# Moving the first tap of the FFN convolution from the Vector engine to the Scalar engine, with a new pair of semaphores

A Trainium2 kernel in raw Bass, reviewed for correctness before it was run.

## The reference

~~~python
import jax, jax.numpy as jnp
from jax import lax
import numpy as np
D_MODEL = 1024
BATCH = 1
SEQ = 512
DEPTH = 2
DEC_BATCH = 8
DEC_SEQ = 8
PAST_LEN = 4096
PAGE_SIZE = 128
POOL_WINDOWS = (2, 4, 8, 16)
POOL_GROUPS = 4
POOL_GW = D_MODEL // 16
POOL_W = POOL_GROUPS * POOL_GW
POOL_KEEP = max(POOL_WINDOWS) - 1
MLA_HEADS = 8
QK_NOPE = D_MODEL // 16
QK_ROPE = D_MODEL // 32
V_HEAD = D_MODEL // 16
Q_LORA = 3 * D_MODEL // 8
KV_LORA = D_MODEL // 4
ROPE_THETA = 10000.0
MLA_SCALE = (QK_NOPE + QK_ROPE) ** -0.5
Q_BLOCK = 128
GM_CHUNK = 128
GM_GROUPS = 4
GM_GC = D_MODEL // 16
GM_W = GM_GROUPS * GM_GC
D_FF = ((8 * D_MODEL // 3 + 255) // 256) * 256
CONV_W = 3
N_GATES = 3
IN_SIZES = (POOL_W, Q_LORA, KV_LORA, QK_ROPE, GM_W, GM_W, N_GATES * D_MODEL)
IN_COLS = sum(IN_SIZES)
IN_SPLITS = tuple(int(v) for v in np.cumsum(IN_SIZES)[:-1])
ALPHA = (2.0 * DEPTH) ** 0.25
BETA = (8.0 * DEPTH) ** -0.25
RMS_EPS = 1e-6
LN_EPS = 1e-5
kernel_name = "hybrid_pool_mla_gmlp_deepnorm_step"
def rmsnorm(x, g):
    xf = x.astype(jnp.float32)
    y = xf * lax.rsqrt(jnp.mean(xf * xf, axis=-1, keepdims=True) + RMS_EPS)
    return (y * g).astype(x.dtype)
def layernorm(x, g, b):
    xf = x.astype(jnp.float32)
    mu = jnp.mean(xf, axis=-1, keepdims=True)
    xc = xf - mu
    var = jnp.mean(xc * xc, axis=-1, keepdims=True)
    return (xc * lax.rsqrt(var + LN_EPS) * g + b).astype(x.dtype)
def rope(x, pos):
    half = x.shape[-1] // 2
    inv = ROPE_THETA ** (-jnp.arange(half, dtype=jnp.float32) / half)
    ang = pos.astype(jnp.float32)[:, None] * inv[None, :]
    cos = jnp.cos(ang)[:, None, :]
    sin = jnp.sin(ang)[:, None, :]
    x1 = x[..., :half].astype(jnp.float32)
    x2 = x[..., half:].astype(jnp.float32)
    return jnp.concatenate([x1 * cos - x2 * sin, x1 * sin + x2 * cos], axis=-1).astype(x.dtype)
def pool_mix(z_pre, z, pos, pool_w, pool_scale):
    B, T, _ = z.shape
    P = z_pre.shape[1]
    ext = jnp.concatenate([z_pre.astype(z.dtype), z], axis=1)
    ef = ext.astype(jnp.float32)
    c = jnp.pad(jnp.cumsum(ef, axis=1), ((0, 0), (1, 0), (0, 0)))
    means = []
    for gi, w in enumerate(POOL_WINDOWS):
        sl = slice(gi * POOL_GW, (gi + 1) * POOL_GW)
        s = c[:, P + 1:P + 1 + T, sl] - c[:, P + 1 - w:P + 1 - w + T, sl]
        cnt = jnp.minimum(pos + 1, w).astype(jnp.float32)[None, :, None]
        means.append(s / cnt)
    d = (jnp.concatenate(means, axis=-1) - ef[:, P:]).astype(z.dtype)
    d = d.reshape(B, T, POOL_GROUPS, POOL_GW)
    y = jnp.einsum("btgc,gcd->btgd", d, pool_w).reshape(B, T, POOL_W) * pool_scale
    return y, ext[:, -POOL_KEEP:]
def mla_attend(q_lat, q_pe, q_pos, ckv, kpe, k_pos):
    s = (jnp.einsum("bqhc,bkc->bhqk", q_lat, ckv, preferred_element_type=jnp.float32)
         + jnp.einsum("bqhr,bkr->bhqk", q_pe, kpe, preferred_element_type=jnp.float32)) * MLA_SCALE
    s = jnp.where(k_pos[None, None, None, :] <= q_pos[None, None, :, None], s, -jnp.inf)
    p = jax.nn.softmax(s, axis=-1).astype(ckv.dtype)
    return jnp.einsum("bhqk,bkc->bqhc", p, ckv)
def prompt_attend(q_lat, q_pe, ckv, kpe, pos):
    B, S = q_lat.shape[0], q_lat.shape[1]
    nb = S // Q_BLOCK
    qlb = q_lat.reshape(B, nb, Q_BLOCK, MLA_HEADS, KV_LORA).swapaxes(0, 1)
    qpb = q_pe.reshape(B, nb, Q_BLOCK, MLA_HEADS, QK_ROPE).swapaxes(0, 1)
    posb = pos.reshape(nb, Q_BLOCK)
    def blk(args):
        ql, qp, qpos = args
        return mla_attend(ql, qp, qpos, ckv, kpe, pos)
    o = lax.map(blk, (qlb, qpb, posb))
    return o.swapaxes(0, 1).reshape(B, S, MLA_HEADS, KV_LORA)
def sample_attend(q_lat, q_pe, ckv, kpe, q_pos, ckv_past, kpe_past):
    keys_c = jnp.concatenate([ckv_past.astype(ckv.dtype), ckv], axis=1)
    keys_r = jnp.concatenate([kpe_past.astype(kpe.dtype), kpe], axis=1)
    k_pos = jnp.arange(keys_c.shape[1], dtype=jnp.int32)
    return mla_attend(q_lat, q_pe, q_pos, keys_c, keys_r, k_pos)
def gmlp_mix(u, v, v_g, v_b, w_s, b_s):
    B, T, _ = u.shape
    vn = layernorm(v, v_g, v_b)
    L = min(T, GM_CHUNK)
    nc = T // L
    ws = jnp.tril(w_s[:, :L, :L])
    vc = vn.reshape(B, nc, L, GM_GROUPS, GM_GC)
    s = jnp.einsum("gts,bnsgc->bntgc", ws, vc) + b_s[:, :L].T[None, None, :, :, None]
    return u * s.reshape(B, T, GM_W), vn
def token_mixer(h, pos, pool_pre, attend, lw):
    B, T, _ = h.shape
    z = h @ lw["w_in"]
    a_in, cq, ckv, kr, u, v, g = jnp.split(z, IN_SPLITS, axis=-1)
    ya, pool_tail = pool_mix(pool_pre, a_in, pos, lw["pool_w"], lw["pool_scale"])
    ya = ya @ lw["w_pool_out"]
    cq = rmsnorm(cq, lw["q_norm_g"])
    q = (cq @ lw["w_uq"]).reshape(B, T, MLA_HEADS, QK_NOPE + QK_ROPE)
    q_pe = rope(q[..., QK_NOPE:], pos)
    q_lat = jnp.einsum("bthn,chn->bthc", q[..., :QK_NOPE], lw["w_uk"])
    ckv = rmsnorm(ckv, lw["kv_norm_g"])
    kpe = rope(kr[:, :, None, :], pos)[:, :, 0, :]
    o_lat = attend(q_lat, q_pe, ckv, kpe)
    yb = jnp.einsum("bthc,chv->bthv", o_lat, lw["w_uv"]).reshape(B, T, MLA_HEADS * V_HEAD)
    yb = yb @ lw["w_mla_out"]
    yc, v_rows = gmlp_mix(u, v, lw["v_norm_g"], lw["v_norm_b"], lw["w_spatial"], lw["b_spatial"])
    yc = yc @ lw["w_gmlp_out"]
    gates = jax.nn.sigmoid(g.reshape(B, T, N_GATES, D_MODEL).astype(jnp.float32)).astype(h.dtype)
    m = gates[:, :, 0] * ya + gates[:, :, 1] * yb + gates[:, :, 2] * yc
    return m @ lw["w_out"], (ckv, kpe, pool_tail, v_rows)
def conv_ffn(h, prefix, w_up, conv_w, conv_b, w_down):
    a = h @ w_up
    T = a.shape[1]
    ext = jnp.concatenate([prefix.astype(a.dtype), a], axis=1)
    c = conv_b + conv_w[0] * ext[:, 0:T]
    for k in range(1, CONV_W):
        c = c + conv_w[k] * ext[:, k:k + T]
    gate, up = jnp.split(c, 2, axis=-1)
    y = (jax.nn.silu(gate) * up) @ w_down
    return y, ext[:, -(CONV_W - 1):]
def setup_inputs(seed: int = 0) -> dict:
    key = jax.random.key(seed)
    ks = iter(jax.random.split(key, 40))
    f32 = jnp.float32
    n_pages = PAST_LEN // PAGE_SIZE
    n_used = DEC_BATCH * n_pages
    n_pool = n_used + n_used // 4
    def nrm(shape, scale):
        return jax.random.normal(next(ks), shape, f32) * scale
    def gain(shape):
        return 1.0 + 0.1 * jax.random.normal(next(ks), shape, f32)
    x_prompt = nrm((BATCH, SEQ, D_MODEL), 1.0)
    x_sample = nrm((DEC_BATCH, DEC_SEQ, D_MODEL), 1.0)
    cache_ckv = nrm((DEPTH, n_pool, PAGE_SIZE, KV_LORA), 1.0)
    cache_kpe = nrm((DEPTH, n_pool, PAGE_SIZE, QK_ROPE), 1.0)
    state_pool = nrm((DEPTH, DEC_BATCH, POOL_KEEP, POOL_W), 1.0)
    state_ffn = nrm((DEPTH, DEC_BATCH, CONV_W - 1, 2 * D_FF), 1.0)
    perm = jax.random.permutation(next(ks), n_pool)
    page_table = perm[:n_used].reshape(DEC_BATCH, n_pages).astype(jnp.int32)
    return {
        "x_prompt": x_prompt,
        "x_sample": x_sample,
        "cache_ckv": cache_ckv,
        "cache_kpe": cache_kpe,
        "state_pool": state_pool,
        "state_ffn": state_ffn,
        "page_table": page_table,
        "w_in": nrm((DEPTH, D_MODEL, IN_COLS), D_MODEL ** -0.5),
        "pool_w": nrm((DEPTH, POOL_GROUPS, POOL_GW, POOL_GW), POOL_GW ** -0.5),
        "pool_scale": gain((DEPTH, POOL_W)),
        "w_pool_out": nrm((DEPTH, POOL_W, D_MODEL), POOL_W ** -0.5),
        "q_norm_g": gain((DEPTH, Q_LORA)),
        "w_uq": nrm((DEPTH, Q_LORA, MLA_HEADS * (QK_NOPE + QK_ROPE)), Q_LORA ** -0.5),
        "kv_norm_g": gain((DEPTH, KV_LORA)),
        "w_uk": nrm((DEPTH, KV_LORA, MLA_HEADS, QK_NOPE), KV_LORA ** -0.5),
        "w_uv": nrm((DEPTH, KV_LORA, MLA_HEADS, V_HEAD), KV_LORA ** -0.5),
        "w_mla_out": nrm((DEPTH, MLA_HEADS * V_HEAD, D_MODEL), (MLA_HEADS * V_HEAD) ** -0.5),
        "v_norm_g": gain((DEPTH, GM_W)),
        "v_norm_b": nrm((DEPTH, GM_W), 0.02),
        "w_spatial": nrm((DEPTH, GM_GROUPS, GM_CHUNK, GM_CHUNK), GM_CHUNK ** -0.5),
        "b_spatial": gain((DEPTH, GM_GROUPS, GM_CHUNK)),
        "w_gmlp_out": nrm((DEPTH, GM_W, D_MODEL), GM_W ** -0.5),
        "w_out": nrm((DEPTH, D_MODEL, D_MODEL), BETA * D_MODEL ** -0.5),
        "ln1_g": gain((DEPTH, D_MODEL)),
        "ln1_b": nrm((DEPTH, D_MODEL), 0.02),
        "w_up": nrm((DEPTH, D_MODEL, 2 * D_FF), D_MODEL ** -0.5),
        "conv_w": nrm((DEPTH, CONV_W, 2 * D_FF), CONV_W ** -0.5),
        "conv_b": nrm((DEPTH, 2 * D_FF), 0.02),
        "w_down": nrm((DEPTH, D_FF, D_MODEL), BETA * D_FF ** -0.5),
        "ln2_g": gain((DEPTH, D_MODEL)),
        "ln2_b": nrm((DEPTH, D_MODEL), 0.02),
    }
def reference(x_prompt, x_sample, cache_ckv, cache_kpe, state_pool, state_ffn, page_table,
              w_in, pool_w, pool_scale, w_pool_out, q_norm_g, w_uq, kv_norm_g, w_uk, w_uv,
              w_mla_out, v_norm_g, v_norm_b, w_spatial, b_spatial, w_gmlp_out, w_out,
              ln1_g, ln1_b, w_up, conv_w, conv_b, w_down, ln2_g, ln2_b):
    B, S, _ = x_prompt.shape
    DB, T, _ = x_sample.shape
    ps = cache_ckv.shape[2]
    n_pages = page_table.shape[1]
    past = n_pages * ps
    pos_p = jnp.arange(S, dtype=jnp.int32)
    pos_s = past + jnp.arange(T, dtype=jnp.int32)
    xp, xs = x_prompt, x_sample
    ckv_p_l, kpe_p_l, ckv_s_l, kpe_s_l = [], [], [], []
    pool_p_l, pool_s_l, ffn_p_l, ffn_s_l, gv_s_l = [], [], [], [], []
    for l in range(DEPTH):
        lw = {"w_in": w_in[l], "pool_w": pool_w[l], "pool_scale": pool_scale[l],
              "w_pool_out": w_pool_out[l], "q_norm_g": q_norm_g[l], "w_uq": w_uq[l],
              "kv_norm_g": kv_norm_g[l], "w_uk": w_uk[l], "w_uv": w_uv[l],
              "w_mla_out": w_mla_out[l], "v_norm_g": v_norm_g[l], "v_norm_b": v_norm_b[l],
              "w_spatial": w_spatial[l], "b_spatial": b_spatial[l],
              "w_gmlp_out": w_gmlp_out[l], "w_out": w_out[l]}
        mix_p, (ckv_p, kpe_p, tail_p, _) = token_mixer(
            xp, pos_p, jnp.zeros((B, POOL_KEEP, POOL_W), xp.dtype),
            lambda ql, qp, c, k: prompt_attend(ql, qp, c, k, pos_p), lw)
        xp = layernorm(ALPHA * xp + mix_p, ln1_g[l], ln1_b[l])
        ffn_p, conv_tail_p = conv_ffn(xp, jnp.zeros((B, CONV_W - 1, 2 * D_FF), xp.dtype),
                                      w_up[l], conv_w[l], conv_b[l], w_down[l])
        xp = layernorm(ALPHA * xp + ffn_p, ln2_g[l], ln2_b[l])
        ckv_past = cache_ckv[l, page_table].reshape(DB, past, KV_LORA)
        kpe_past = cache_kpe[l, page_table].reshape(DB, past, QK_ROPE)
        mix_s, (ckv_s, kpe_s, tail_s, v_s) = token_mixer(
            xs, pos_s, state_pool[l],
            lambda ql, qp, c, k: sample_attend(ql, qp, c, k, pos_s, ckv_past, kpe_past), lw)
        xs = layernorm(ALPHA * xs + mix_s, ln1_g[l], ln1_b[l])
        ffn_s, conv_tail_s = conv_ffn(xs, state_ffn[l], w_up[l], conv_w[l], conv_b[l], w_down[l])
        xs = layernorm(ALPHA * xs + ffn_s, ln2_g[l], ln2_b[l])
        ckv_p_l.append(ckv_p)
        kpe_p_l.append(kpe_p)
        ckv_s_l.append(ckv_s)
        kpe_s_l.append(kpe_s)
        pool_p_l.append(tail_p)
        pool_s_l.append(tail_s)
        ffn_p_l.append(conv_tail_p)
        ffn_s_l.append(conv_tail_s)
        gv_s_l.append(v_s)
    n_new_pages = (B * S) // ps
    new_ckv_prompt = jnp.stack(ckv_p_l).reshape(DEPTH, n_new_pages, ps, KV_LORA)
    new_kpe_prompt = jnp.stack(kpe_p_l).reshape(DEPTH, n_new_pages, ps, QK_ROPE)
    new_ckv_sample = jnp.stack(ckv_s_l)
    new_kpe_sample = jnp.stack(kpe_s_l)
    new_pool_prompt = jnp.stack(pool_p_l)
    new_pool_sample = jnp.stack(pool_s_l)
    new_ffn_prompt = jnp.stack(ffn_p_l)
    new_ffn_sample = jnp.stack(ffn_s_l)
    new_gmlp_v_sample = jnp.stack(gv_s_l)
    return (xp, xs, new_ckv_prompt, new_kpe_prompt, new_ckv_sample, new_kpe_sample,
            new_pool_prompt, new_pool_sample, new_ffn_prompt, new_ffn_sample, new_gmlp_v_sample)
_drawn_inputs = setup_inputs
def setup_inputs(seed=0):
    import zlib
    import numpy as np
    out = dict(_drawn_inputs(seed))
    spreads = {}
    factors = {'cache_ckv': 8.0, 'cache_kpe': 8.0, 'q_norm_g': 8.0, 'v_norm_b': 3.007, 'conv_b': 6.681}
    for name, (base, spread) in spreads.items():
        noise = np.random.default_rng([zlib.crc32(name.encode()), seed]).standard_normal(out[name].shape)
        drawn = base * np.exp(spread * noise) if base else spread * noise
        out[name] = __import__('jax').numpy.asarray(drawn.astype(out[name].dtype))
    for name, factor in factors.items():
        out[name] = (out[name] * factor).astype(out[name].dtype)
    return out
~~~

## The kernel before

This version passed the check below.

Parts that the change does not touch are left out, as marked.

~~~python
from contextlib import ExitStack
import concourse.bass as bass
from concourse import mybir
F32 = mybir.dt.float32
F32R = mybir.dt.float32r
I32 = mybir.dt.int32
ALU = mybir.AluOpType
ACT = mybir.ActivationFunctionType
AX = mybir.AxisListType
P = 128
D = 1024
DT = D // P
SEQ = 512
DB, DS = 8, 8
NS = DB * DS
T = SEQ + NS
HT = T // 2
DEPTH = 2
PAGES = 32
WINDOWS = (2, 4, 8, 16)
KEEP = max(WINDOWS) - 1
HEADS, NOPE, ROPE, VH = 8, 64, 32, 64
QL, KL = 384, 256
QT, KT = QL // P, KL // P
FF = 2816
FT = FF // P
FH = FT // 2
SCALE = float((NOPE + ROPE) ** -0.5)
ALPHA = float((2.0 * DEPTH) ** 0.25)
RMS_EPS, LN_EPS = 1e-6, 1e-5
NEG = -1.0e30
# ... lines 32 to 34 left out
EXTP = KEEP + SEQ
EXTS = KEEP + DS
EXT = EXTP + DB * EXTS
CVP, CVS = 2 + SEQ, 2 + DS
CV = CVP + DB * CVS
GP = 2
NG = PAGES // GP
NQ = 4
NU2 = DB * NG // NQ
HP = P // 2
ROPE_AT = (0, 2, 1, 3)
ROW = 2 * KL + HP
KEYS_AT = ROW
FROW = ROW + 4 * P
W_IN, W_UQ, W_MIX, W_OUT, W_FFN = 0, 12, 14, 46, 54
W_HALF = 2 * FH + DT
NW = W_FFN + 2 * W_HALF
UW = FH * P
WSTEP = 128
IN_FIRST = (0, 1, 2, 3, 4, 10)
UP_FIRST = (0, 2, 4)
U_INA, U_IN, U_UQ, U_MIX, U_OUT, U_UPA = 0, 6, 18, 20, 52, 68
U_FFN, U_DOWN = (74, 104), (96, 126)
NU = 142
M_INA, M_IN, M_UQ, M_MIX, M_OUT, M_UPA = 0, 3, 9, 12, 36, 44
M_FFN, M_DOWN = (47, 62), (58, 73)
NM = 81
# ... lines 62 to 76 left out
RAW_OF = [_slots(u)[0] for u in range(NU)] * DEPTH
SPLIT_OF = [_slots(u)[1] for u in range(NU)] * DEPTH
LANDING = [RAW_OF[:u + 1].count(RAW_OF[u]) for u in range(DEPTH * NU)]
RAW_BEFORE = [max([v for v in range(u) if RAW_OF[v] == RAW_OF[u]], default=None) for u in range(DEPTH * NU)]
C_PS, C_QG, C_KG, C_VG, C_VB, C_1G, C_1B, C_2G, C_2B = 0, 2, 5, 7, 9, 11, 19, 27, 35
C_CW, C_CB = 43, 43 + 3 * 2 * FT
NPAR = C_CB + 2 * FT
N_STORES = 7
B_SP, B_WS, B_PW, B_BS, B_BD = 0, 2 * DB * KEEP, 2 * DB * KEEP + 512, 2 * DB * KEEP + 768, 2 * DB * KEEP + 1024
BRANCH_W = B_BD + 4 * NS
N_MEET = 1
CONST_COLS = [("ident", 128), ("rot", 128), ("cos", T), ("sin", T), ("triu", 128), ("cmask", 128),
              ("two_i", 64), ("bmask", 64), ("ones", 128), ("sel", 512), ("swap", 128),
              ("ramp", 32), ("invw", 2), ("maskn", 256), ("pmod", 1), ("rmask", 3)]
CONST_W = sum(n for _, n in CONST_COLS)
def build(nc, x_t, x_save, cache_wide, page_table, branch_in, w_uk, w_ukt, w_uv, state_ffn_t, params,
# ... lines 93 to 95 left out
    with ctx:
        TB = T * 4
# ... lines 98 to 116 left out
        X = at("X", [P, DT, T], F32, r_x)
        XS2 = at("XS2", [P, DT, 2, T], F32R, r_xs)
        XH, XL = XS2[:, :, 0, :], XS2[:, :, 1, :]
        LSQ = at("LS2", [P, DT, 2, T], F32, r_xs)[:, :, 1, :]
        Z = at("Z", [P, 10, T], F32, r_z)
        CQH = at("CQH", [P, QT, T], F32R, r_xs)
        CQL = at("CQL", [P, QT, T], F32R, r_xs + 3 * TB)
        QR = at("QR", [P, 2, T], F32, r_xs + 6 * TB)
        ROT = at("ROT", [P, 3, T], F32, r_xs + 8 * TB)
        QNH = at("QNH", [P, 4, T], F32R, r_m)
        QNL = at("QNL", [P, 4, T], F32R, r_m + 4 * TB)
        QPE = at("QPE", [P, 2, T], F32, r_m + 8 * TB)
        KPF = at("KPF", [P, T], F32, r_m + 10 * TB)
        o = r_m + 11 * TB
        QS = at("QS", [P, 4, NS], F32, o); o += 4 * NS * 4
        CKS = at("CKS", [P, KT, NS], F32, o); o += KT * NS * 4
        VN = at("VN", [NS, KL], F32, o); o += KL * 4
        CKH = at("CKH", [P, KT, T], F32R, o); o += KT * TB
        CKL = at("CKL", [P, KT, T], F32R, o); o += KT * TB
        QSPZ1 = at("QSPZ1", [P, 512], F32, o); o += 2048
        assert o <= r_m + 17 * TB
        OAC = at("OAC", [P, DB, KL], F32, r_m + 17 * TB)
        o = r_m
        SQ = at("SQ", [P, 3, T], F32, o); o += 3 * TB
        T2 = at("T2", [P, 2, EXT], F32, o); o += 2 * EXT * 4
        RS = at("RS", [P, 3, T], F32, o); o += 3 * TB
        VT = at("VT", [P, 5, 256], F32, o); o += 5120
        WST = at("WST", [P, 4, P], F32, o); o += 2048
        BDW = at("BDW", [NS, 4, NS], F32, o); o += 1024
        T1 = at("T1", [P, 2, EXT], F32, o); o += 2 * EXT * 4
        EX = at("EX", [P, 2, EXT], F32, o); o += 2 * EXT * 4
        o = max(o, r_m + 17 * TB)
        BRI = at("BRI", [P, BRANCH_W], F32, o); o += BRANCH_W * 4
        assert o <= r_m + 2 * FH * TB
        SQV = at("SQV", [P, 2, T], F32, o); o += 2 * TB
        assert o <= r_m + 2 * FH * TB
        DD = at("DD", [P, 2, T], F32, r_t)
        YA = at("YA", [P, 2, T], F32, r_y)
        YC = at("YC", [P, 2, T], F32, r_y + 2 * TB)
        YL = at("YL", [P, 4, T], F32R, r_y)
        OLS = at("OLS", [P, KT, 512], F32, r_m)
        WUK2 = at("WUK2", [P, KT, 512], F32, r_q)
        WUKT = at("WUKT", [P, 4, KL], F32, r_q + 4096)
        KNH = at("KNH", [P, 4, SEQ], F32R, r_q)
        QSF = at("QSF", [P, KT, 512], F32, r_q + 8192)
        QSPZ0 = at("QSPZ0", [P, 512], F32, r_q + 12288)
        WUV = at("WUV", [P, KT, 512], F32, r_q + 14336)
        QSP = (QSPZ0, QSPZ1)
        RAW = [at(f"RAW{n}", [P, NQ, FROW], F32, o) for n, o in
# ... lines 166 to 168 left out
        KNL = at("KNL", [P, 4, SEQ], F32R, o); o += 8192
        PP = at("PP", [P, 2, SEQ], F32, o); o += 4096
        QSR = at("QSR", [P, KT, 512], F32, o); o += 4096
# ... lines 172 to 174 left out
        PT = at("PT", [P, 4, P], F32, o); o += 2048
        assert o <= r_z + 11 * TB
        DG = at("DG", [P, DB, NS], F32, r_t)
        PRB = at("PRB", [P, 512], F32, r_t)
        o = r_t + 2048
        NMX = at("NMX", [P, DB, 5], F32, o); o += DB * 5 * 4
        SU = at("SU", [P, DB, 4], F32, o); o += DB * 16
        AL = at("AL", [P, DB, 4], F32, o); o += DB * 16
        LR = at("LR", [P, DB], F32, o); o += DB * 4
        MXI = at("MXI", [P, 4], F32, o); o += 16
        SUI = at("SUI", [P, 4], F32, o); o += 16
        CMB = at("CMB", [P, 2, DB], F32, o); o += 2 * DB * 4
        CDF = at("CDF", [P, 2, DB], F32, o); o += 2 * DB * 4
        CEX = at("CEX", [P, 2, DB], F32, o); o += 2 * DB * 4
        CWT = at("CWT", [P, 2, DB], F32, o); o += 2 * DB * 4
        VT8 = at("VT8", [P, 4, 512], F32, r_m + 11 * TB + (4 + KT) * NS * 4 + KL * 4)
        WUKH = at("WUKH", [P, KT, 512], F32R, r_z)
        WUKL = at("WUKL", [P, KT, 512], F32R, r_z + 6 * TB)
        WUVL = at("WUVL", [P, KT, 512], F32R, r_z + 4096)
        WUVH = at("WUVH", [P, KT, 512], F32R, r_z + 8 * TB)
        MAX = at("MAX", [P, 2, 16, 2], F32, r_t + 4096)
        SUM = at("SUM", [P, 2, 16, 2], F32, r_t + 4096 + 256)
        YBH = at("YBH", [P, 4, T], F32R, r_z)
        YBL = at("YBL", [P, 4, T], F32R, r_z + 4 * TB)
        SIG = at("SIG", [P, 3, T], F32, r_z + 8 * TB)
        YH = at("YH", [P, 4, T], F32R, r_q)
        MX = at("MX", [P, T], F32, r_q + 4 * TB)
        MT = at("MT", [P, T], F32, r_q + 5 * TB)
        MH = at("MH", [P, DT, T], F32R, r_m)
        ML = at("ML", [P, DT, T], F32R, r_m + DT * TB)
        XS = at("XS", [P, T], F32, r_q)
        RN = at("RN", [P, T], F32, r_q + TB)
        SS = at("SS", [P, T], F32, r_q + 2 * TB)
        SFT = at("SFT", [P, 2 * FT, 16], F32, r_z + 22528)
        o = r_z
        EB = at("EB", [P, 2, CV], F32, o); o += 2 * CV * 4
        CC = at("CC", [P, 2, CV], F32, o); o += 2 * CV * 4
        SL = at("SL", [P, CV], F32, o); o += CV * 4
        HX = at("HX", [P, T], F32, o); o += TB
        STASH = at("STASH", [P, 6, HT], F32, o); o += 6 * HT * 4
        assert o <= r_z + 22528
        TAIL = at("TAIL", [P, 2 * FH, 18], F32, r_t)
        HH = at("HH", [P, FH, T], F32R, r_m)
        HL = at("HL", [P, FH, T], F32R, r_m + FH * TB)
        WS = [at(f"WS{n}", [P, UW if n in (0, 1, 5, 6) else D], F32, o) for n, o in
              enumerate((r_w, r_w + 3 * UW * 4, r_m + 16 * TB, r_m + 16 * TB + D * 4, r_t, r_q + 3 * TB, r_q + 3 * TB + UW * 4))]
        WH = [at(f"WH{n}", [P, D if n in (2, 3) else UW], F32R, o) for n, o in
              enumerate((r_w + UW * 4, r_w + 4 * UW * 4, r_y, r_q + 8192, r_z, r_z + 2 * UW * 4,
                         r_xs, r_xs + 2 * UW * 4))]
        WL = [at(f"WL{n}", [P, D if n in (2, 3) else UW], F32R, o) for n, o in
              enumerate((r_w + 2 * UW * 4, r_w + 5 * UW * 4, r_y + D * 4, r_q + 8192 + D * 4,
                         r_z + UW * 4, r_z + 3 * UW * 4, r_xs + UW * 4, r_xs + 3 * UW * 4))]
        CST = at("CST", [P, CONST_W], F32, r_c)
        PARS = at("PARS", [P, DEPTH * NPAR], F32, r_p)
        IDXS = at("IDXS", [P, 2, DB * NG], I32, r_i)
        PTB = at("PTB", [P, DB * PAGES], I32, r_z + 3 * TB)
        PTF = at("PTF", [P, 2, DB * NG], F32, r_z + 3 * TB + 1024)
        SPL = BRI[:, B_SP:B_WS].rearrange("p (i n) -> p i n", i=2)
        WSN = BRI[:, B_WS:B_PW].rearrange("p (g t) -> p g t", g=4)
        PWB = BRI[:, B_PW:B_BS].rearrange("p (i d) -> p i d", i=2)
        BDI = BRI[0:NS, B_BD:BRANCH_W].rearrange("p (g t) -> p g t", g=4)
        BSP = BRI[:, B_BS:B_BD].rearrange("p (i t) -> p i t", i=2)
# ... lines 237 to 242 left out
        KPZ = (KPF, KPZ1)
        PS = ctx.enter_context(nc.psum_tensor("PS", [P, 8, 512], F32))
        CREDIT = {
            "mm_done0": 1, "mm_done1": 1, "mm_free0": 1, "mm_free1": 1,
            "pv_mm": 3, "o_acc": 1,
            "e_free0": 1, "e_free1": 1,
        }
        S = {}
        for names in (
                "w_landed0 w_landed1 w_landed2 w_landed3 w_landed4 w_landed5 w_landed6 w_hi w_lo",
                "mm_done0 mm_done1 mm_free0 mm_free1",
                "met_pe met_act met_dve past",
                "consts params table x_in0 x_in1 x_in2 x_in3 x_in_b x_hi x_saved y_stored "
                "stored",
                "n_xs n_sum n_xc n_sq n_sqs n_ss n_var n_std n_xn n_x n_hi n_lo",
                "br_in z_ev v_sum v_centred v_sq v_ss v_var v_std v_scaled v_norm v_turned vt",
                "q_sq q_ss q_var q_std kv_sq kv_ss kv_var kv_std q_lat kv_lat",
                "mask dd ya_mm ya tl sp_mm yc_bias yc",
                "wuk_in wuv_in cq_hi cq_lo ck_hi kr_rot rot_read kpe qn_hi qr rq_mm rq_ev qpe vn_mm "
                "qs_mm qs_even qs_odd qsp_mm",
                "g_landed0 g_landed1 g_landed2 g_landed3 qs_turned",
                "in_mm in_max in_exp in_turned in_pt in_pv in_set s_mm s_max s_exp p_turned "
                "pt_ev pv_mm o_acc cmb sw_mm cdf cex dg ol_mm ols",
                "wuk2_in pre_hi pre_lo kn_mm kn_hi kn_lo v_mm v_even v_odd",
                "a_s_mm a_max a_exp a_scaled a_turned a_pt0 a_pt1 a_pv yb_hi yb_lo",
                "xr_hi xr_lo y_hi y_lo m_sum m_hi m_lo",
                "sf_in e_prefix0 e_prefix1 e_free0 e_free1 c_ready silu h_ready h_hi h_lo",
        ):
            for name in names.split():
                S[name] = ctx.enter_context(nc.semaphore("s_" + name))
        def past(e):
            e.sem_inc(S["past"], 1)
        def raw_of(u):
            return RAW[u % 4]
        def score_bank(u):
            return 2 * (u % 2)
        def score_banks(u):
            return PS[:, score_bank(u):score_bank(u) + 2, 0:256]
        def landings(l, u):
            return (l * NU2 + u) // 4 + 1
        def prompt_unit(u):
            qt = 3 - u % 4
            return u // 4, qt, slice(qt * P, (qt + 1) * P)
        def meet(e, mine, l, k):
            e.drain().then_inc(S[mine], 1)
            for other in ("met_pe", "met_act", "met_dve"):
                e.wait_ge(S[other], l * N_MEET + k + 1)
            past(e)
        def half_of(half):
            return slice(half * HT, (half + 1) * HT)
        def param(l, c):
            return PARS[:, l * NPAR + c:l * NPAR + c + 1]
        def ln(n, half, k=DT):
            return (2 * n + half) * DT + k
        def h2(ap):
            return ap.rearrange("p (h t) -> p h t", h=2)
        def tile(tensor, i):
            return tensor[:, bass.ds(i, 1), :].rearrange("p o t -> p (o t)")
        def pair(par, rows=slice(0, P)):
            return PS[rows, 2 * par:2 * par + 2, 0:HT]
# ... lines 303 to 310 left out
        def _(sp):
# ... lines 312 to 318 left out
            def units(l, u0, unit, n, width):
                with sp.Fori(0, n // 2) as i:
                    for par in range(2):
                        sp.wait_ge(S["w_lo"], l * NU + u0 + 2 * i + par - 1)
                        past(sp)
                        sp.dma_start(WS[par][:, 0:width],
                                     w_units[bass.ds(l * NW + unit + 2 * i + par, 1), :, 0:width]
                                     .rearrange("u p c -> (u p) c")).then_inc(S[f"w_landed{par}"], WSTEP)
            fetch(0, U_INA, W_IN + IN_FIRST[0], D)
# ... lines 328 to 378 left out
        def _(pool):
            for name, n in CREDIT.items():
                pool.sem_inc(S[name], n)
            def norm(l, n, m0):
                def sum_up(half, k):
                    u = 8 * half + k
                    pool.wait_ge(S[f"mm_free{u % 2}"], CREDIT[f"mm_free{u % 2}"] + l * NM + m0 + u // 2 + 1)
                    if k == 0:
                        return
# ... lines 388 to 422 left out
            for l in range(DEPTH):
                for u in range(NU2):
# ... lines 425 to 430 left out
                    if u == 1:
                        pool.wait_ge(S["mm_done0"], CREDIT["mm_done0"] + l * NM + M_UQ + 2)
                        pool.wait_ge(S["w_lo"], l * NU + U_UQ + 2)
                    if u == 2:
# ... lines 435 to 451 left out
        def _(act):
# ... lines 453 to 465 left out
            act.dma_start(PTB[:, :], page_table.rearrange("b n -> (b n)").partition_broadcast(P))\
                .then_inc(S["table"], 16)
            act.dma_start(PARS[:, :], params.rearrange("p l n -> p (l n)")).then_inc(S["params"], 16)
            weight_hi(U_INA + 3)
            def squares(n, half, ks):
# ... lines 471 to 478 left out
            def normal_hi(n, half, ks):
                h, b0 = half_of(half), (C_1B, C_2B)[n % 2]
                for k in ks:
# ... lines 482 to 486 left out
                    if n == 2 * DEPTH - 1:
                        nc.scalar.activation(X[:, k, h], X[:, k, h], ACT.Identity,
                                             bias=param(n // 2, b0 + k)).then_inc(S["n_x"], 1)
                    else:
                        nc.scalar.activation(XH[:, k, h], X[:, k, h], ACT.Identity,
                                             bias=param(n // 2, b0 + k)).then_inc(S["n_hi"], 1)
            def half_passes(l, n, u0, m0, width):
                for u in range(16):
                    act.wait_ge(S[f"mm_done{u % 2}"], CREDIT[f"mm_done{u % 2}"] + l * NM + m0 + u // 2 + 1)
                    nxt = l * NU + u0 + u + 4
                    if nxt < DEPTH * NU:
                        if u == 15:
                            act.wait_ge(S["w_lo"], l * NU + u0 + 16)
                        if n % 2 == 1 and u == 2:
                            act.wait_ge(S["h_lo"], (l + 1) * 2 * FH)
                        weight_hi(nxt, width if u < 12 else D)
                    if u == 7:
# ... lines 504 to 513 left out
            def first_halves(l, n, u0, m0, u1, evict):
                def done(a):
                    act.wait_ge(S[f"mm_done{a % 2}"], CREDIT[f"mm_done{a % 2}"] + l * NM + m0 + a // 2 + 1)
                if n >= 0:
                    squares(n, 1, (0, 1, 2, 3))
# ... lines 519 to 542 left out
            for l in range(DEPTH):
# ... lines 544 to 562 left out
                for m in range(12):
                    act.wait_ge(S[f"mm_done{m % 2}"], CREDIT[f"mm_done{m % 2}"] + l * NM + M_IN + m // 2 + 1)
                    if m == 1:
                        act.dma_start(WUV[:, :, :], w_uv[bass.ds(l, 1)].rearrange("o (k p) h v -> p (o k) (h v)", p=P))\
# ... lines 567 to 626 left out
                def query_tile(n, par, count):
                    act.wait_ge(S[f"mm_done{par}"], CREDIT[f"mm_done{par}"] + l * NM + M_UQ + count)
                    copy(QS[:, n, :], PS[:, 2 * par + 1, HT - NS:HT])
                    copy(h2(QNH[:, n, :]), pair(par)).then_inc(S["qn_hi"], 1)
                def rope_tile(u, par, count):
                    act.wait_ge(S[f"mm_done{par}"], CREDIT[f"mm_done{par}"] + l * NM + M_UQ + count)
                    copy(h2(QR[:, u, :]), pair(par)).then_inc(S["qr"], 1)
                    act.wait_ge(S["qr"], l * 2 + u + 1)
# ... lines 635 to 694 left out
                def exponentials(u):
# ... lines 696 to 701 left out
                    nc.scalar.activation(AL[:, b, j:j + 1], NMX[:, b, j:j + 1], ACT.Exp,
                                         bias=NMX[:, b, j + 1:j + 2], scale=-1.0).then_inc(S["s_exp"], 1)
                def prompt_exponentials(v):
                    n = prompt_unit(v)[2].stop
# ... lines 706 to 756 left out
                def mix_tile(i, first=False):
                    for g in range(3):
                        act.wait_ge(S[f"mm_done{g % 2}"], CREDIT[f"mm_done{g % 2}"] + l * NM + M_MIX + 3 * i + g // 2 + 1)
                        nc.scalar.activation(h2(SIG[:, g, :]), pair(g % 2), ACT.Sigmoid)\
                            .then_inc(S[f"mm_free{g % 2}"], 1)
                        if first and g == 2:
                            sample_rows()
# ... lines 764 to 767 left out
                        if first and g == 1:
                            sample_outputs()
                    act.wait_ge(S["mm_done1"], CREDIT["mm_done1"] + l * NM + M_MIX + 3 * i + 3)
                    weight_hi_in_loop(1, LANDING[l * NU + U_MIX + 5] + 2 * i)
                    act.wait_ge(S["m_sum"], l * DT + i + 1)
# ... lines 773 to 776 left out
                for par in range(2):
                    act.wait_ge(S[f"mm_done{par}"], CREDIT[f"mm_done{par}"] + l * NM + M_OUT)
                weight_hi(l * NU + U_OUT + 2)
                act.wait_ge(S["m_lo"], (l + 1) * DT)
                past(act)
                act.dma_start(SFT[:, :, :], state_ffn_t[bass.ds(l, 1)].rearrange("o p n c -> p (o n) c"))\
                    .then_inc(S["sf_in"], 16)
                weight_hi(l * NU + U_OUT + 3)
                half_passes(l, 2 * l, U_OUT, M_OUT, D)
                def stash(a):
                    copy(STASH[:, a, :], PS[:, 2 * (a % 2), 512 - HT:512]).then_inc(S[f"mm_free{a % 2}"], 1)
                first_halves(l, 2 * l, U_UPA, M_UPA, U_FFN[0], stash)
                act.wait_ge(S["w_lo"], l * NU + U_FFN[0])
                act.wait_ge(S["sf_in"], (l + 1) * 16)
                nc.scalar.preload_act_table(ACT.Silu)
                def up_tile(hf, j, width, halved=None, last=False):
                    n0 = (l * 2 + hf) * FH + j
                    u0 = l * NU + U_FFN[hf] + 2
                    for par in range(2):
                        act.wait_ge(S[f"mm_done{par}"], CREDIT[f"mm_done{par}"] + l * NM + M_FFN[hf] + j + 1)
                        if last and par == 1:
                            weight_hi_in_loop(par, LANDING[u0 + par] + j, width)
                        act.wait_ge(S[f"e_free{par}"], CREDIT[f"e_free{par}"] + n0)
                        pre = seqs(EB[:, par, CVP:CV], CVS)
                        copy(pre[:, :, 0:2], SFT[:, bass.ds(par * FT + hf * FH + j, 1), :]
                             .rearrange("p o (b w) -> p (o b) w", b=DB)).then_inc(S[f"e_prefix{par}"], 1)
                        if halved is None:
                            copy(EB[:, par, 2:CVP], packed(par)[:, 0:SEQ])
                        else:
                            copy(EB[:, par, 2:2 + HT], STASH[:, 2 * halved + par, :])
                            copy(EB[:, par, 2 + HT:CVP], packed(par)[:, HT:SEQ])
                        copy(pre[:, :, 2:CVS], packed(par)[:, SEQ:T].rearrange("p (b t) -> p b t", b=DB))\
                            .then_inc(S[f"mm_free{par}"], 1)
                        if not last or par == 0:
                            weight_hi_in_loop(par, LANDING[u0 + par] + j, width)
                        if par == 0:
                            act.wait_ge(S["c_ready"], n0 + 1)
                            nc.scalar.activation(SL[:, 0:CV - 2], CC[:, 0, 0:CV - 2], ACT.Silu)\
                                .then_inc(S["silu"], 1)
                    if last:
                        weight_hi(l * NU + U_DOWN[1] + 2, UW)
                    act.wait_ge(S["h_ready"], n0 + 1)
                    copy(HH[:, j, :] if isinstance(j, int) else tile(HH, j), HX[:, :]).then_inc(S["h_hi"], 1)
                for hf in range(2):
                    first = 2 * len(UP_FIRST) if hf == 0 else 0
                    for j in range(first):
                        up_tile(hf, j, D, UP_FIRST.index(j) if j in UP_FIRST else None)
                    with act.Fori(first, FH - 1) as j:
                        up_tile(hf, j, D)
                    up_tile(hf, FH - 1, UW, last=hf == 1)
                    act.dma_start(o_tail[l, hf], TAIL[:, :, :]).then_inc(S["stored"], 16)
                    if hf == 0:
                        for m in range(DT):
                            u = l * NU + U_DOWN[hf] + m + 2
                            act.wait_ge(S[f"mm_done{m % 2}"], CREDIT[f"mm_done{m % 2}"] + l * NM + M_DOWN[hf] + m // 2 + 1)
                            weight_hi(u, UW if m < DT - 2 else D)
                    else:
# ... lines 834 to 842 left out
        def _(pe):
# ... lines 844 to 861 left out
            def tile_of(l, u, slot, m, par, kts, xh, xl, w=None, parts=None, before=0, at0=0, only=(0, 1), among=None):
                pe.wait_ge(S["w_lo"], l * NU + u + 1)
                pe.wait_ge(S[f"mm_free{par}"], CREDIT[f"mm_free{par}"] + l * NM + m)
                w = w or weights_of(slot)
                def out(half):
# ... lines 867 to 879 left out
            def feature_sum(n, half, l, m0):
# ... lines 881 to 883 left out
                if half == 1:
                    pe.wait_ge(S["mm_free1"], CREDIT["mm_free1"] + l * NM + m0 + 8)
                    mm = pe.matmul(PS[:, 4 + half, 0:HT], C["ones"], X[:, DT - 1, h], start=False, stop=True)
                mm.then_inc(S["n_sum"], 1)
# ... lines 888 to 902 left out
            def half_passes(l, n, u0, m0, kts, xh, xl, parts, before):
                for u in range(2):
                    pe.wait_ge(S["w_lo"], l * NU + u0 + u + 1)
                    pe.wait_ge(S[f"mm_free{u}"], CREDIT[f"mm_free{u}"] + l * NM + m0)
                    halves(range(kts - 1), (0,), weights_of(SPLIT_OF[u0 + u]), xh, xl, lambda half: PS[:, 2 * u, 0:HT], kts - 1,
                           (lambda k: pe.wait_ge(S[parts], before + k + 1)) if u == 0 else None)
# ... lines 909 to 921 left out
            for l in range(DEPTH):
# ... lines 923 to 1014 left out
                pe.wait_ge(S["pre_lo"], 2 * l + 1)
                pe.wait_ge(S["mm_free0"], CREDIT["mm_free0"] + l * NM + M_MIX)
                prompt_keys(0)
                prompt_keys(1)
# ... lines 1019 to 1029 left out
                turn_rope(1)
                pe.wait_ge(S["mm_free1"], CREDIT["mm_free1"] + l * NM + M_MIX)
                for ct in range(KT):
                    mm = pe.transpose(PS[0:NS, 2, ct * P:(ct + 1) * P], Z[:, 3 + ct, SEQ:T], ident)
# ... lines 1034 to 1225 left out
        def _(dve):
# ... lines 1227 to 1235 left out
            def centre(n, half, ks):
                h = half_of(half)
                for k in ks:
                    dve.wait_ge(S["n_sum"], 2 * n + half + 1)
                    dve.scalar_tensor_tensor(out=X[:, k, h], in0=PS[:, 4 + half, 0:HT], scalar=-1.0 / D,
                                             in1=X[:, k, h], op0=ALU.mult, op1=ALU.add).then_inc(S["n_xc"], 1)
            def variance(n, half):
                dve.wait_ge(S["n_ss"], 2 * n + half + 1)
# ... lines 1244 to 1255 left out
            def normal_lo(n, half, k):
# ... lines 1257 to 1263 left out
                dve.scalar_tensor_tensor(out=XL[:, k, h], in0=X[:, k, h], scalar=param(n // 2, (C_1B, C_2B)[n % 2] + k),
                                         in1=XH[:, k, h].bitcast(F32), op0=ALU.add, op1=ALU.subtract).then_inc(S["n_lo"], 1)
            def half_passes(l, n, u0, m0, width, residual):
                for u in range(16):
                    par, half, k = u % 2, u // 8, u % 8
                    dve.wait_ge(S[f"mm_done{par}"], CREDIT[f"mm_done{par}"] + l * NM + m0 + u // 2 + 1)
                    x = X[:, k, half_of(half)]
                    dve.scalar_tensor_tensor(out=x, in0=x, scalar=residual, in1=PS[:, 2 * par + half, 0:HT],
                                             op0=ALU.mult, op1=ALU.add).then_inc(S[f"mm_free{par}"], 1)
                    if u == 11:
                        inverse_root(n, 0)
# ... lines 1275 to 1344 left out
            for l in range(DEPTH):
# ... lines 1346 to 1358 left out
                def pool_tile(i, par):
                    dve.tensor_copy(EX[:, i, KEEP:KEEP + HT], PS[:, 2 * par, 0:HT])
                    dve.tensor_copy(EX[:, i, KEEP + HT:EXTP], PS[:, 2 * par + 1, 0:SEQ - HT])
                    dve.tensor_copy(seqs(EX[:, i, EXTP:EXT], EXTS)[:, :, KEEP:EXTS],
                                    PS[:, 2 * par + 1, SEQ - HT:HT].rearrange("p (b t) -> p b t", b=DB))\
                        .then_inc(S[f"mm_free{par}"], 1)
                def mean_square(k, bank, n, eps, sem):
                    dve.tensor_scalar(h2(RS[:, k, :]), pair(bank), 1.0 / n, eps, ALU.mult, ALU.add).then_inc(S[sem], 1)
                def inverse(k):
                    dve.reciprocal(RS[:, k, :], RS[:, k, :])
# ... lines 1369 to 1381 left out
                for m in range(11):
# ... lines 1383 to 1395 left out
                    if m == 5:
                        dve.wait_ge(S["mm_done1"], CREDIT["mm_done1"] + l * NM + M_IN + 3)
                        pool_tile(0, 1)
                        dve.wait_ge(S["q_ss"], l + 1)
# ... lines 1400 to 1405 left out
                    if m == 6:
                        dve.wait_ge(S["mm_done0"], CREDIT["mm_done0"] + l * NM + M_IN + 4)
                        pool_tile(1, 0)
                        dve.wait_ge(S["q_std"], l + 1)
# ... lines 1410 to 1462 left out
                def query_lo(n, par):
                    dve.wait_ge(S["qn_hi"], l * 4 + n + 1)
                    lo(h2(QNL[:, n, :]), pair(par), h2(QNH[:, n, :])).then_inc(S[f"mm_free{par}"], 1)
                def rope_query(u):
                    dve.wait_ge(S["rq_mm"], l * 2 + u + 1)
                    dve.tensor_tensor(h2(ROT[:, u, :]), pair(3), h2(C["sin"]), ALU.mult).then_inc(S["rq_ev"], 1)
                    dve.tensor_tensor(QPE[:, u, :], QR[:, u, :], C["cos"], ALU.mult)
                    dve.drain()
                    dve.tensor_tensor(QPE[:, u, :], QPE[:, u, :], ROT[:, u, :], ALU.add).then_inc(S["qpe"], 1)
                query_lo(0, 0)
                dve.wait_ge(S["kr_rot"], l + 1)
                dve.tensor_tensor(h2(ROT[:, 2, :]), pair(2), h2(C["sin"]), ALU.mult).then_inc(S["rot_read"], 1)
                dve.tensor_tensor(Z[:, 5, :], Z[:, 5, :], C["cos"], ALU.mult)
                dve.drain()
                dve.tensor_tensor(Z[:, 5, :], Z[:, 5, :], ROT[:, 2, :], ALU.add).then_inc(S["kpe"], 1)
                query_lo(1, 1)
                dve.wait_ge(S["z_ev"], (l + 1) * 16)
# ... lines 1480 to 1541 left out
                def accumulate(u):
# ... lines 1543 to 1549 left out
                    dve.scalar_tensor_tensor(out=OAC[:, b, :], in0=OAC[:, b, :], scalar=al, in1=PS[:, 7, 0:KL],
                                             op0=ALU.mult, op1=ALU.add).then_inc(S["o_acc"], 1)
                def maxima(v):
                    n = prompt_unit(v)[2].stop
# ... lines 1554 to 1559 left out
                    dve.tensor_scalar(MAX[:, 1, v, :], MAX[:, 0, v, :], -SCALE, None, ALU.mult)\
                        .then_inc(S["a_max"], 1)
                def scale(v):
                    n = prompt_unit(v)[2].stop
                    for e in range(2):
# ... lines 1565 to 1611 left out
                def merge_weights():
# ... lines 1613 to 1622 left out
                    dve.drain()
                    dve.tensor_tensor(CWT[:, 1, :], CDF[:, 0, :], CDF[:, 1, :], ALU.add)
                    dve.drain()
                    dve.reciprocal(CWT[:, 1, :], CWT[:, 1, :])
# ... lines 1627 to 1640 left out
                def mix_tile(i, first=False):
                    m = l * NM + M_MIX + 3 * i
                    u = l * NU + U_MIX + 4 * i
                    weight_lo_in_loop(u + 2, 0)
# ... lines 1645 to 1659 left out
                    dve.drain()
                    dve.tensor_tensor(MX[:, :], MX[:, :], MT[:, :], ALU.add)
                    dve.drain()
                    dve.wait_ge(S["mm_done1"], CREDIT["mm_done1"] + m + 3)
# ... lines 1664 to 1666 left out
                    dve.drain()
                    dve.tensor_tensor(MX[:, :], MX[:, :], MT[:, :], ALU.add).then_inc(S["m_sum"], 1)
                    dve.wait_ge(S["m_hi"], l * DT + i + 1)
                    lo(tile(ML, i), MX[:, :], tile(MH, i)).then_inc(S["m_lo"], 1)
                mix_tile(0, first=True)
                with dve.Fori(1, DT) as i:
                    mix_tile(i)
                for u in (2, 3):
                    weight_lo(l * NU + U_OUT + u)
                half_passes(l, 2 * l, U_OUT, M_OUT, D, ALPHA)
                first_halves(l, 2 * l, U_UPA, U_FFN[0])
                for par in range(2):
                    dve.memset(EB[:, par, 0:2], 0.0)
                def up_tile(hf, j, width, halved=False, last=False):
                    n0 = (l * 2 + hf) * FH + j
                    u0 = l * NU + U_FFN[hf] + 2 * j
                    for par in range(2):
                        if last and par == 1:
                            weight_lo_in_loop(u0 + 3, 1, width)
                        dve.wait_ge(S[f"e_prefix{par}"], n0 + 1)
                        dve.wait_ge(S[f"mm_free{par}"], CREDIT[f"mm_free{par}"] + l * NM + M_FFN[hf] + j + 1)
                        c = par * FT + hf * FH + j
                        e, cc = EB[:, par, :], CC[:, par, 0:CV - 2]
                        def tap(k):
                            return PARS[:, bass.ds(l * NPAR + C_CW + k * 2 * FT + c, 1)]
                        dve.tensor_scalar(cc, e[:, 2:CV], tap(2), PARS[:, bass.ds(l * NPAR + C_CB + c, 1)],
                                          ALU.mult, ALU.add)
                        dve.tensor_copy(TAIL[:, bass.ds(par * FH + j, 1), 0:2]
                                        .rearrange("p o k -> p (o k)"), e[:, SEQ:CVP])
                        dve.drain()
                        if halved:
                            weight_lo_in_loop(u0 + 2 + par, par, width)
                        dve.scalar_tensor_tensor(out=cc, in0=e[:, 1:CV - 1], scalar=tap(1), in1=cc,
                                                 op0=ALU.mult, op1=ALU.add)
                        dve.tensor_copy(TAIL[:, bass.ds(par * FH + j, 1), 2:18]
                                        .rearrange("p o (b k) -> p (o b) k", b=DB),
                                        seqs(e[:, CVP:CV], CVS)[:, :, DS:CVS])
                        dve.drain()
                        dve.scalar_tensor_tensor(out=cc, in0=e[:, 0:CV - 2], scalar=tap(0), in1=cc,
                                                 op0=ALU.mult, op1=ALU.add).then_inc(S[f"e_free{par}"], 1)
                        if par == 0:
                            dve.drain().then_inc(S["c_ready"], 1)
                            if not halved:
                                weight_lo_in_loop(u0 + 2, 0, width)
                    dve.drain()
                    dve.wait_ge(S["silu"], n0 + 1)
                    dve.tensor_tensor(HX[:, 0:SEQ], SL[:, 0:SEQ], CC[:, 1, 0:SEQ], ALU.mult)
                    dve.tensor_tensor(HX[:, SEQ:T].rearrange("p (b t) -> p b t", b=DB),
                                      seqs(SL[:, CVP:CV], CVS)[:, :, 0:DS],
                                      seqs(CC[:, 1, CVP:CV], CVS)[:, :, 0:DS], ALU.mult)\
                        .then_inc(S["h_ready"], 1)
                    if not halved and not last:
                        weight_lo_in_loop(u0 + 3, 1, width)
                    dve.wait_ge(S["h_hi"], n0 + 1)
                    at = HL[:, j, :] if isinstance(j, int) else tile(HL, j)
                    lo(at, HX[:, :], HH[:, j, :] if isinstance(j, int) else tile(HH, j)).then_inc(S["h_lo"], 1)
                for hf in range(2):
                    if hf == 1:
# ... lines 1725 to 1732 left out
                    if hf == 0:
                        dve.wait_ge(S["n_x"], ln(2 * l, 1))
                        for m in range(DT):
                            par = m % 2
                            dve.wait_ge(S[f"mm_done{par}"], CREDIT[f"mm_done{par}"] + l * NM + M_DOWN[0] + m // 2 + 1)
                            x = X[:, m, :]
                            dve.scalar_tensor_tensor(out=h2(x), in0=h2(x), scalar=ALPHA, in1=pair(par),
                                                     op0=ALU.mult, op1=ALU.add).then_inc(S[f"mm_free{par}"], 1)
                            weight_lo(l * NU + U_DOWN[0] + m + 2, UW if m < DT - 2 else D)
                        dve.drain()
# ... lines 1743 to 1788 left out
def _weight_units(w):
# ... lines 1790 to 1795 left out
    for l in range(DEPTH):
        w_in = w["w_in"][l]
        starts = [UV0 + 256, UV0 + 384, 256, 384, 512, 0, P, 256 + QL, 256 + QL + P, None, UV0, UV0 + P]
        for m, c0 in enumerate(starts):
            put(l, W_IN + m, np.tile(w_in[:, KR0:KR0 + ROPE], (1, 4)) if c0 is None else w_in[:, c0:c0 + P])
# ... lines 1801 to 1823 left out
def _branch_inputs(w):
    import numpy as np
    out = np.zeros((DEPTH, P, BRANCH_W), np.float32)
    for l in range(DEPTH):
        out[l, :, B_SP:B_WS] = _per_feature(w["state_pool"][l].reshape(DB * KEEP, 256)).reshape(P, -1)
        out[l, :, B_WS:B_PW] = w["w_spatial"][l].transpose(2, 0, 1).reshape(P, -1)
        for g in range(4):
# ... lines 1831 to 1834 left out
            out[l, 0:NS, B_BD + g * NS:B_BD + (g + 1) * NS] = np.tile(w["w_spatial"][l, g, 0:DS, 0:DS].T, (DB, DB))
# ... lines 1836 to 1857 left out
_INS = ["x_t", "cache_wide", "page_table", "branch_in", "w_uk", "w_ukt", "w_uv", "state_ffn_t",
        "params", "w_units", "consts"]
_OUTS = {"y": (P, DT, T), "ckv": (DEPTH, P, KT, T), "kpe": (DEPTH, ROPE, T), "pool_p": (DEPTH, P, 2, KEEP),
         "pool_s": (DEPTH, P, 2, DB * KEEP), "tail": (DEPTH, 2, P, 2 * FH, 18), "gv": (DEPTH, DB, DS, 256)}
def kernel(**inputs):
# ... lines 1863 to 1877 left out
    for name in _INS:
        a = np.ascontiguousarray(laid[name] if name in laid else w[name])
        arrays[f"in_{name}"] = a
        args.append(nc.dram_tensor(f"in_{name}", a.shape, mybir.dt.from_np(a.dtype), kind="ExternalInput").ap())
    for name, shape in _OUTS.items():
        args.append(nc.dram_tensor(f"out_{name}", shape, F32, kind="ExternalOutput").ap())
    args.insert(1, nc.dram_tensor("x_save", (P, DT, T), F32, kind="Internal").ap())
# ... lines 1885 to 1888 left out
~~~

## The change

Each up-projection tile runs a three-tap causal convolution, and all three taps were computed on the Vector engine. The change gives the bias and the last tap to the Scalar engine, as one Identity activation with per-partition scale and bias, straight after that engine has filled `EB`. The Vector engine then waits on `c_begun0` or `c_begun1` and adds the other two taps in place. This removes one full-width Vector instruction and one drain per half tile.

~~~diff
--- before.py
+++ after.py
@@ -265,9 +265,9 @@
                 "pt_ev pv_mm o_acc cmb sw_mm cdf cex dg ol_mm ols",
                 "wuk2_in pre_hi pre_lo kn_mm kn_hi kn_lo v_mm v_even v_odd",
                 "a_s_mm a_max a_exp a_scaled a_turned a_pt0 a_pt1 a_pv yb_hi yb_lo",
                 "xr_hi xr_lo y_hi y_lo m_sum m_hi m_lo",
-                "sf_in e_prefix0 e_prefix1 e_free0 e_free1 c_ready silu h_ready h_hi h_lo",
+                "sf_in e_prefix0 e_prefix1 e_free0 e_free1 c_begun0 c_begun1 c_ready silu h_ready h_hi h_lo",
         ):
             for name in names.split():
                 S[name] = ctx.enter_context(nc.semaphore("s_" + name))
         def past(e):
@@ -806,8 +806,13 @@
                             copy(EB[:, par, 2:2 + HT], STASH[:, 2 * halved + par, :])
                             copy(EB[:, par, 2 + HT:CVP], packed(par)[:, HT:SEQ])
                         copy(pre[:, :, 2:CVS], packed(par)[:, SEQ:T].rearrange("p (b t) -> p b t", b=DB))\
                             .then_inc(S[f"mm_free{par}"], 1)
+                        c = par * FT + hf * FH + j
+                        act.wait_ge(S[f"mm_free{par}"], CREDIT[f"mm_free{par}"] + l * NM + M_FFN[hf] + j + 1)
+                        nc.scalar.activation(CC[:, par, 0:CV - 2], EB[:, par, 2:CV], ACT.Identity,
+                                             scale=PARS[:, bass.ds(l * NPAR + C_CW + 4 * FT + c, 1)],
+                                             bias=PARS[:, bass.ds(l * NPAR + C_CB + c, 1)]).then_inc(S[f"c_begun{par}"], 1)
                         if not last or par == 0:
                             weight_hi_in_loop(par, LANDING[u0 + par] + j, width)
                         if par == 0:
                             act.wait_ge(S["c_ready"], n0 + 1)
@@ -1688,15 +1693,13 @@
                         c = par * FT + hf * FH + j
                         e, cc = EB[:, par, :], CC[:, par, 0:CV - 2]
                         def tap(k):
                             return PARS[:, bass.ds(l * NPAR + C_CW + k * 2 * FT + c, 1)]
-                        dve.tensor_scalar(cc, e[:, 2:CV], tap(2), PARS[:, bass.ds(l * NPAR + C_CB + c, 1)],
-                                          ALU.mult, ALU.add)
                         dve.tensor_copy(TAIL[:, bass.ds(par * FH + j, 1), 0:2]
                                         .rearrange("p o k -> p (o k)"), e[:, SEQ:CVP])
-                        dve.drain()
                         if halved:
                             weight_lo_in_loop(u0 + 2 + par, par, width)
+                        dve.wait_ge(S[f"c_begun{par}"], n0 + 1)
                         dve.scalar_tensor_tensor(out=cc, in0=e[:, 1:CV - 1], scalar=tap(1), in1=cc,
                                                  op0=ALU.mult, op1=ALU.add)
                         dve.tensor_copy(TAIL[:, bass.ds(par * FH + j, 1), 2:18]
                                         .rearrange("p o (b k) -> p (o b) k", b=DB),
~~~

## The check

The check is the build for the chip, then a run in the instruction-level simulator with its race detector on. The run must end, and the outputs must be finite and agree with the reference within bounds. The ways it can end:

A. it passes
B. a data race: two accesses to the same memory (SBUF, PSUM or DRAM) that nothing orders, a PSUM bank conflict among them
C. a semaphore race: a wait that different increments can meet, or an increment or clear that is not ordered with a wait and can change what the wait sees
D. deadlock or hang: instructions wait on each other for ever, whether the build finds the cycle, the simulator stops, or the run times out
E. NaN or inf turns up in an output or on the way
F. wrong values: finite, but they differ from the reference by more than the check allows
G. a read of memory that was never written or still holds another tile's data, or an access out of bounds
H. the build refuses the kernel: no space, an operand or instruction that the hardware rules do not allow, or a check of the builder such as low-precision accumulation
I. the chip stops the program with an error

## The review, before the run

**`CC`, the buffer with a new writer.** The Scalar engine now writes `CC[:, par, 0:CV - 2]`.
- The Vector engine reads it only after `dve.wait_ge(S[f"c_begun{par}"], n0 + 1)`, so read-after-write is closed.
- The dangerous direction is the overwrite in tile j+1. The last Vector reader of `CC[:, 1]` is the `HX` product. Its second half increments `h_ready`, and the Scalar engine waits `h_ready >= n0 + 1` before its `HH` copy, so it cannot start tile j+1 earlier.
- The last reader of `CC[:, 0]` is the Scalar engine's own Silu. The Vector engine waits on `silu` before `h_ready`, so the same wait covers it.
- Two products make `HX` and only the second increments. The `HH` copy already relied on that in the version that passed.

**`EB`.** The activation reads `EB[:, par, 2:CV]`, which the same engine has just written, and same-engine order alone would not do.
- The new wait on `mm_free{par}` at `... M_FFN[hf] + j + 1` is the value the Vector engine already uses for the same bytes. The last copy into `EB` meets it.
- The prefix copy and the prompt copy come earlier on the same queue. The Vector engine already trusted this semaphore for the prompt copy, which has no increment of its own.
- Columns 0:2, which the Vector engine zeroes, are outside the range read. Columns 2:CVP and both parts of each sample row are written, so nothing unwritten is read.
- Overwriting `EB` waits for `e_free{par}`. That comes from a Vector instruction behind `c_begun{par}`, hence behind the new read.

**Shared storage under `CC`.** CV is 594, so `EB` takes bytes 0 to 4752 of `r_z` and `CC` takes 4752 to 9504.
- This overlaps `YBH`, the first bytes of `YBL`, and `WH[4]` and `WL[4]`.
- Before the first `CC` write the Scalar engine waits for `mm_done` of the FFN tile. TensorE has then finished the earlier matmuls that read these bytes. The same holds at the start of the second half, after the down projection.
- The last tile's new access is ordered through `c_begun`, `h_ready` and `h_lo`. `half_passes` waits on `h_lo` at `u == 2` of the down projection.

**Counts.**
- `c_begun{par}` gets one increment per tile and parity, 11 per half over 2 halves and 2 layers. The wait `n0 + 1` with `n0 = (l * 2 + hf) * FH + j` matches, and no credit is needed.
- Only the Scalar engine increments it. It cannot get a tile ahead, because it waits for `h_ready`.
- In this phase `mm_free` is raised by this engine alone.
- The semaphore list grows from 151 to 153 names, against the 256 on the core, of which some are reserved.

**Deadlock.**
- In the halved tiles the Vector engine runs `weight_lo_in_loop` before waiting for `c_begun`. The matching `weight_hi_in_loop` follows the activation, and the activation needs only the Scalar engine's own increment.
- In ordinary tiles the Scalar engine issues the high part before waiting for `c_ready` or `h_ready`.
- For the last tile, parity 1, both sides keep their old early positions. No cycle appears.

**Removed drain.** It separated the old first tap from the second, and `c_begun` now does that. The `TAIL` copy it also followed feeds nothing before the output DMA, which comes after `h_ready`. The drain before tap 0 remains.

**Indices and numerics.**
- Scale column `C_CW + 4 * FT + c` is `C_CW + k * 2 * FT + c` with k = 2, and the bias column is unchanged.
- Input and output are both 592 columns, with the same alignment as before.
- Identity gives `scale * in + bias` in fp32. The Trainium skill's ScalarE page lists identity among the fillers of every table set and allows [128,1] pointers for scale and bias, so Silu's set can stay.
- The Scalar engine has already read `PARS` in `normal_hi`, so the parameter load is ordered before it.

**Least trusted place.** Inside `Fori` both scale and bias have loop-dependent addresses on an activation. The old `tensor_scalar` had two such pointers on the Vector engine, and this engine already reads `SFT` at a loop-dependent offset. A refusal by the build is possible but not indicated.

A 89%, B 3%, C 1%, D 1%, E 0.5%, F 1%, G 0.5%, H 3.5%, I 0.5%

Forecast: A

## The result

The version failed with a data race.

~~~text
RaceCondition: Single-core race (core 0)
READ(m_EB_129) without proper synchronization with prior op WRITE(m_EB_129) which is DVE instruction #572, but this READ is only synchronized with DVE instructions through #570.
Prior Instruction I-16248 : DVE Memset out=[dt.float32@m_EB_129_set:[[1188, 128], [1, 2]]] mode=Const constant=0 
Current Instruction I-16256 : DVE TensorScalarPtr wait:S[s_c_begun0]>=1 out=[dt.float32@m_CC_130_set:[[1188, 128], [1, 592]]] in=[dt.float32@m_EB_129_set+1:[[1188, 128], [1, 592]], dt.float32@m_PARS_161_set+87:[[438, 128], [1, 1]], dt.float32@m_CC_130_set:[[1188, 128], [1, 592]]] op0=AluOpType.mult reverse0=False op1=AluOpType.add reverse1=False apply_transpose=False is_tensor_scalar_addr=False is_scalar_tensor_tensor=True is_tensor_tensor_scan=False negate_second_output=False 
~~~

## The repair

A later version passed the same check. Against the failing version:

~~~diff
--- before.py
+++ after.py
@@ -1676,18 +1676,19 @@
                 mix_tile(0, first=True)
                 with dve.Fori(1, DT) as i:
                     mix_tile(i)
                 for u in (2, 3):
                     weight_lo(l * NU + U_OUT + u)
                 half_passes(l, 2 * l, U_OUT, M_OUT, D, ALPHA)
                 first_halves(l, 2 * l, U_UPA, U_FFN[0])
                 for par in range(2):
                     dve.memset(EB[:, par, 0:2], 0.0)
+                dve.drain()
                 def up_tile(hf, j, width, halved=False, last=False):
                     n0 = (l * 2 + hf) * FH + j
                     u0 = l * NU + U_FFN[hf] + 2 * j
                     for par in range(2):
                         if last and par == 1:
                             weight_lo_in_loop(u0 + 3, 1, width)
                         dve.wait_ge(S[f"e_prefix{par}"], n0 + 1)
                         dve.wait_ge(S[f"mm_free{par}"], CREDIT[f"mm_free{par}"] + l * NM + M_FFN[hf] + j + 1)
                         c = par * FT + hf * FH + j
~~~

## Why

The race is on column 1 of `EB[:, 0, :]`, between two Vector instructions. The new semaphore traffic with the Scalar engine is not at fault. The change removed a drain that had a second duty.

Before the FFN tiles of each layer, the Vector engine zeroes the two prefix columns:

`for par in range(2): dve.memset(EB[:, par, 0:2], 0.0)`

In the version that passed, the first tile then ran the first tap over `e[:, 2:CV]`, the copy of `e[:, SEQ:CVP]` into `TAIL`, and `dve.drain()`. Only after that came the second tap, with `in0=e[:, 1:CV - 1]`. The first tap and the `TAIL` copy do not touch columns 0 and 1. The second tap is the first instruction to read column 1, and the drain before it also ordered that read after the memset.

The change deletes that drain together with the first tap and puts `dve.wait_ge(S[f"c_begun{par}"], n0 + 1)` in its place. This wait orders the Vector engine after the Scalar engine's activation. It would cover the memset only if the Scalar engine had first waited, directly or through another engine, for something the Vector engine raises after the memset. The printed waits offer nothing of the kind:
- `e_free0` at `CREDIT[...] + n0` is 1 for the first tile, which the pool's credit alone meets.
- `e_prefix0` is raised by the Scalar engine itself.
- In this phase `mm_free0` is raised by the Scalar engine's own copy.
- `mm_done0` and the `w_lo` count awaited before `up_tile` rest partly on code that is left out; the tool's #570 shows that neither carries the memset.

The tool's numbers place the access:
- `CV` is 594, so a row of `EB` is 1188 elements. The memset's output starts at offset 0, which is parity 0. The read starts at +1.
- The scalar is at `PARS` +87. With `l` = 0 and `k` = 1, the column is `C_CW + 2 * FT + c` = 43 + 44 + 0, so `c` = 0, hence parity 0, `hf` = 0, `j` = 0.
- The wait `s_c_begun0>=1` gives `n0` = 0.

So this is the second tap of the very first tile of layer 0. The memset is Vector instruction #572, and the read is known to follow Vector instructions only through #570.

The other readers in that tile are covered. The third tap reads column 0, but the drain after the second `TAIL` copy is still there. Parity 1's taps come after parity 0's remaining drains, which follow both memsets. Later tiles of the same half are covered likewise. By the printed code, only the first tile after the memsets is exposed.

The repair adds one line, `dve.drain()` straight after the memset loop. The wait, the taps and the `TAIL` copies stay as they were in the failing version. A drain waits for the engine to go idle, so both memsets have completed before any tap issues. This is a real ordering and does not merely silence the check. It costs one drain per layer, while the two drains saved per tile stay saved. The activation, `c_begun0`, `c_begun1` and the Scalar engine's wait on `mm_free` survive in the passing version and are not themselves at fault.

Two things are not settled. The evidence does not show which earlier wait or drain brings the known order to #570. The lines at `if hf == 1:` are left out, so whether the prefix columns are written again there cannot be told. The repaired version passes either way.

## On a chip

Harm is unlikely but not excluded: the Trainium skill's VectorE page reports stale same-engine reads without a semaphore between consecutive instructions, and says one intervening Vector instruction removes them. Here the code puts at least the other memset and a `TAIL` copy between the two, besides the wait for `c_begun0`. If the read were stale, column 1 would carry leftover bytes into the convolution's first prompt position; no chip run is shown.

## The review in hindsight

The step that fell short is "**Removed drain.** It separated the old first tap from the second, and `c_begun` now does that." That is true but incomplete: of the instructions before the drain, the review weighed only the first tap and the `TAIL` copy. A drain orders every earlier Vector instruction against every later one, so each earlier write that a later tap reads had to be listed.

The review came close with "Columns 0:2, which the Vector engine zeroes, are outside the range read." That is true of the activation, which reads `EB[:, par, 2:CV]`. It was not asked of the second tap, whose `in0=e[:, 1:CV - 1]` begins inside the zeroed columns.

Both lines are printed: `dve.memset(EB[:, par, 0:2], 0.0)` just before `up_tile`, and the shifted read directly below the new wait. Walking the first tile from the memset to that read, after the deletion, finds, in the printed lines, no drain and no wait that carries the memset's completion; the body of `weight_lo_in_loop`, which a halved tile runs in between, is left out. The letter B was given 3%. The review's place of least trust, the loop-dependent pointers on the activation, caused no trouble in the repaired version.

## What to carry to other kernels

When a change deletes a drain, list every earlier write on that engine that any later instruction reads or overwrites, and every earlier read whose bytes a later instruction overwrites, including accesses made before the loop, and find a new order for each. A wait on another engine's semaphore orders this engine's own earlier writes only if that engine first waited for them, directly or through a third engine. Check the first trip separately: set-up writes such as a prefix memset may be ordered only by a drain inside the body, and shifted slices can reach edge columns that the main slice misses.
